# A change to a kernel

A Trainium2 kernel in raw Bass. Each change is traced through the code before it is run; then its result is given, and at the end why.

## The inputs

From the reference program:

~~~python
D_MODEL = 1024
BATCH = 1
SEQ = 512
DEPTH = 1
CHUNK = 64
N_PREV_CHUNKS = 8
HEAD_DIM = 64
N_HEADS_A = 8
REL_CLIP = 128
N_HEADS_B = 8
N_KV_B = 2
N_IDX_HEADS = 8
IDX_DIM = 64
TOPK_MAX = 256
Q_BLOCK = 128
ROPE_THETA = 500000.0
ROT_DIM = HEAD_DIM // 4
D_FF = 2816
EPS = 1e-6
WIDTH_A = N_HEADS_A * HEAD_DIM
WIDTH_B = N_HEADS_B * HEAD_DIM
WIDTH_KV_B = N_KV_B * HEAD_DIM
SPLIT_SIZES = (WIDTH_A, WIDTH_A, WIDTH_A,
               WIDTH_B, WIDTH_KV_B, WIDTH_KV_B,
               N_IDX_HEADS * IDX_DIM, IDX_DIM,
               N_IDX_HEADS,
               D_MODEL, D_MODEL)
D_IN = sum(SPLIT_SIZES)
N_MIXERS = 2
SB_HEADS = 16
SB_HEAD_DIM = D_MODEL // SB_HEADS
LRU_WIDTH = D_MODEL
LRU_BLOCKS = 16
LRU_BLOCK_W = LRU_WIDTH // LRU_BLOCKS
LRU_C = 8.0
CONV_W = 4
NORM_EPS = 1e-6
_drawn_inputs = setup_inputs
def setup_inputs(seed=0):
    out = dict(first_inputs(seed))
    for name, value in second_inputs(seed + 1).items():
        if name != "x":
            out[name + "_2"] = value
    return out
def setup_inputs(seed=0):
    import zlib
    import numpy as np
    out = dict(_drawn_inputs(seed))
    spreads = {}
    factors = {'n1_g': 4.362,
     'n2_g': 4.548,
     'rel_bias': 4.402,
     'n3_g': 6.512,
     'l0_ff1_norm_2': 6.249,
     'l0_mix_norm_2': 4.459,
     'l0_sb_q_norm_2': 8.0,
     'l0_sb_k_norm_2': 8.0,
     'l0_ff2_norm_2': 8.0}
    for name, (base, spread) in spreads.items():
        noise = np.random.default_rng([zlib.crc32(name.encode()), seed]).standard_normal(out[name].shape)
        drawn = base * np.exp(spread * noise) if base else spread * noise
        out[name] = __import__('jax').numpy.asarray(drawn.astype(out[name].dtype))
    for name, factor in factors.items():
        out[name] = (out[name] * factor).astype(out[name].dtype)
    return out
~~~

## The kernel

This version passes the check below. Parts that the changes do not touch are left out, as marked.

~~~python
import itertools
from contextlib import ExitStack
import numpy as np
import concourse.bass as bass
from concourse import mybir
F32, F32R, BF16 = mybir.dt.float32, mybir.dt.float32r, mybir.dt.bfloat16
ACT, ALU = mybir.ActivationFunctionType, mybir.AluOpType
P = 128
TOK = 512
D = 1024
DT = D // P
FT = 2816 // P
QT = TOK // P
HD = 64
# ... lines 15 to 19 left out
NSLOT = 4
# ... lines 21 to 23 left out
UK = 8
DOWN = [(0, 8), (8, 16), (16, FT)]
UP_UNITS, DOWN_UNITS = 2 * FT, len(DOWN) * DT
PROJ_UNITS, GATE_UNITS, QKV_UNITS, OUT_UNITS = 23, 3 * DT, 3 * DT, DT
PAIRS = SB_HEADS // 2
FFN_UNITS = UP_UNITS + DOWN_UNITS
# ... lines 30 to 39 left out
FFN_BASE = [U_FFN1, U_FFN2, U_FFN3, U_FFN4]
# ... lines 41 to 51 left out
ROPE = [n for n, (what, _) in enumerate(PROJ) if what in (KI, QI, KB, QB)]
VALUES = [n for n, (what, _) in enumerate(PROJ) if what in (VA, VB)]
# ... lines 54 to 89 left out
def parts(m):
    at = 0
    for n, (br, i, c) in enumerate(STEPS[m]):
        yield FIRST[m] + n, br, i, c, slice(at, at + P * (i + 1))
# ... lines 94 to 117 left out
def build(nc, ctx, weights, consts, consts_b, ropes, rel, gain_cols, head_gains, x, out):
# ... lines 119 to 134 left out
    X = place("x_sb", [P, DT, TOK])
# ... lines 136 to 138 left out
    w_hi = [place(f"w_hi{s}", [P, UK, P], F32R) for s in range(NSLOT)]
    w_lo = [place(f"w_lo{s}", [P, UK, P], F32R) for s in range(NSLOT)]
# ... lines 141 to 151 left out
    h_hi = place("h_hi", [P, FT, TOK], F32R, at)
    h_lo = place("h_lo", [P, FT, TOK], F32R, at)
    scratch = place("scratch", [P, 7, TOK], F32, at)
    sum_hi.append(place("sum2_hi", [P, TOK], F32R, [region + 2 * FT * TOK * 4 + 2 * TOK * 4]))
    sum_lo.append(place("sum2_lo", [P, TOK], F32R, [region + 2 * FT * TOK * 4]))
    at = [region]
    first_squares = place("first_squares", [P, DT, TOK], F32, at)
    to_round = place("to_round", [P, P], F32, at)
    zeros = place("zeros", [P, TOK], BF16, at)
    at = [region]
    qa = place("qa", [P, 2, TOK], F32, at)
    ka = place("ka", [P, 2, TOK], F32, at)
    va = place("va", [P, 2, QT, P], F32, at)
    bias = place("bias", [P, HEADS, TOK], F32, at)
    rope = place("rope", [P, 2, TOK], F32, at)
    qb = place("qb", [P, 4, TOK], F32, at)
    kb = place("kb", [P, TOK], F32, at)
    vb = place("vb", [P, QT, P], F32, at)
    mask = [place(f"mask{i}", [P, P * (i + 1)], F32, at) for i in range(QT)]
    at = [region + 25 * TOK * 4]
    p_t = [place("p_t", [P, 2, TOK], F32, at), scratch[:, 4:6, :]]
    v_flat = place("v_flat", [P, TOK], F32, at)
    o_hi = [place("oa_hi", [P, 4, TOK], F32R, at)]
    o_lo = [place("oa_lo", [P, 4, TOK], F32R, at)]
    over_ob = [at[0]]
    o_hi += [place("ob_hi", [P, 4, TOK], F32R, at)]
    o_lo += [place("ob_lo", [P, 4, TOK], F32R, at)]
    assert at[0] <= region + 2 * FT * TOK * 4
    p_all = place("p_all", [P, 2, QT, TOK], F32, [over_ob[0]])
    qi = place("qi", [P, 4, TOK], F32, over_ob)
    ki = place("ki", [P, TOK], F32, over_ob)
    at = [region]
    gates = place("gates", [P, 2 * DT, TOK], F32, at)
    at = [region + 12 * TOK * 4]
    m_hi = place("m_hi", [P, DT, TOK], F32R, at)
    m_lo = place("m_lo", [P, DT, TOK], F32R, at)
    def gate(j):
        return gates[:, (j + 12) % 16, :]
    wide = [P * (i + 1) for i in range(QT)]
    col = [wide[3] + wide[2], wide[3] + wide[2] + wide[0], wide[3], 0]
    long = [TOK - P * j for j in range(QT)]
    row = [0, long[0], long[0] + long[1] + long[3], long[0] + long[1]]
    turned = 3 * TOK
    SBW = sum(wide)
    at = [region]
    sb_q = [place(f"sb_q_{part}", [P, TOK], F32R, at) for part in ("hi", "lo")]
    sb_k = [place(f"sb_k_{part}", [P, TOK], F32R, at) for part in ("hi", "lo")]
    q_both = [place(f"q_both_{a}", [P, TOK], F32R, at) for a in range(2)]
    k_twice = [[place(f"k_{part}_twice_{a}", [P, TOK], F32R, at) for part in ("hi", "lo")] for a in range(2)]
    sb_v = place("sb_v", [P, QT, P], F32, at)
    so_hi = place("so_hi", [P, DT, TOK], F32R, at)
    so_lo = place("so_lo", [P, DT, TOK], F32R, at)
    sb_e = place("sb_e", [P, SBW], F32, at)
    sb_s = place("sb_s", [P, SBW], F32, at)
    sb_w = [place(f"sb_w_{a}", [P, SBW], F32, at) for a in range(2)]
    goes_on = place("goes_on", [P, SBW], F32, at)
    qk_sq = [[place(f"q_sq_{part}", [P, TOK], F32R, at) for part in ("hi", "lo")]]
    assert at[0] <= region + 2 * FT * TOK * 4
    at = [region + 2 * FT * TOK * 4 + 2 * TOK * 4]
# ... lines 211 to 217 stand in the diff
        tables_scaled plain_made rope_sined rope_cosed rope_turned rope_added
        wi_made ki_twice wt_turned wt_copied v_made v_turned v_copied
        idx_done relu_done idx_added score_ready top_found top_taken mask_ready bias_ready
        s_done s_biased p_made inv_made p_normed p_turned pt_copied pv_done o_hi_done
        o_lo_done gate_in gate_sig branch_gated merged m_hi_done m_lo_done
        qk_made qk_sq_done qk_sq_hi qk_sq_split qk_ms qk_ln qk_inv qk_normed qk_hi qk_split sv_made sv_turned sv_copied first_k goes_on_made
        z_done abs_done e_done l_done sp_done sums_done lw_done
        w_done w_turned w_copied sb_pv so_hi_done so_lo_done x_part again_done stored""".split()
    S = {name: ctx.enter_context(nc.semaphore(name)) for name in names}
    raw_landed = [ctx.enter_context(nc.semaphore(f"raw_landed{s}")) for s in range(NSLOT)]
    stacked = [ctx.enter_context(nc.semaphore(f"stacked{a}")) for a in range(2)]
    x_landed = [ctx.enter_context(nc.semaphore(f"x_landed{k}")) for k in range(DT)]
    def evacuated_1(n):
        what, t = PROJ[n]
        if n in ROPE:
            return S["rope_cosed"], ROPE.index(n) + 1
        if n in VALUES:
            return S["v_made"], VALUES.index(n) + 1
        return S["plain_made"], 2 * t + 1 + (what == KA)
    def evacuated_between(n):
        if n < len(PROJ) - PROJ_ALONE:
            return evacuated_1(PROJ_ALONE + n)
        return S["gate_in"], n + PROJ_ALONE - len(PROJ) + 1
    def unit_between(n):
        return U_PROJ + PROJ_ALONE + n
    def evacuated_2(n):
        c, t = STREAM[n]
        return (S["sv_made"], t + 1) if c == 2 else (S["qk_made"], 2 * t + c + 1)
    block = ctx.enter_context(nc.Block())
    @block.sync
    def _(sp):
        def load(u, s):
            sp.dma_start(raw[s][:, :, :], weights[u]).then_inc(raw_landed[s], 16)
        def load_next(turn, s):
            sp.wait_ge(S["lo_done"], NSLOT * turn + (s + 1 - NSLOT))
            load(NSLOT * turn + s, s)
        def load_half(u, second):
            half, landed = (slice(UK // 2, UK), raw_landed[u]) if second else (slice(0, UK // 2), S[f"half_landed_{u}"])
            sp.dma_start(raw[u][:, half, :], weights[u, :, half, :]).then_inc(landed, 16)
        def load_x(k):
            sp.dma_start(X[:, k, :], x[:, k, :]).then_inc(x_landed[k], 16)
        load_half(0, False)
        load_x(0)
        load_half(1, False)
        for k in range(1, UK // 2):
            load_x(k)
        load_half(0, True)
        load_half(1, True)
        for k in range(UK // 2, DT):
            load_x(k)
        load(2, 2)
        sp.dma_start(const[:, :, :], consts[:, 0:2]).then_inc(S["consts_in"], 16)
        sp.dma_start(to_round[:, :], consts[:, 3]).then_inc(S["to_round_in"], 16)
        load(3, 3)
        sp.dma_start(head_gain[:, 0:2], head_gains).then_inc(S["head_gains_in"], 16)
        with sp.Fori(1, U_PROJ // NSLOT) as it:
            for s in range(NSLOT):
                load_next(it, s)
        for n, (what, t) in enumerate(PROJ):
            sp.wait_ge(S["lo_done"], U_PROJ + n + 1 - NSLOT)
            s = (U_PROJ + n) % NSLOT
            sp.dma_start(raw[s][:, :, :], weights[U_PROJ + STORED[what] + t]).then_inc(raw_landed[s], 16)
        for u in range(U_GATE, AGAIN):
            sp.wait_ge(S["lo_done"], u + 1 - NSLOT)
            load(u, u % NSLOT)
        with sp.Fori(AGAIN // NSLOT, U_QKV // NSLOT) as it:
            for s in range(NSLOT):
                load_next(it, s)
        def stack(t):
            order = [(0, 0), (1, 0), (0, 1), (1, 1)] if t == 0 else [(0, 0), (0, 1), (1, 0), (1, 1)]
            for c, a in order:
                part = (sb_q, sb_k)[c]
# ... lines 290 to 293 left out
                rows = slice(HD * a, HD * a + HD)
                for e, ready in ((0, S["qk_hi"]), (1, S["qk_split"])):
                    sp.wait_ge(ready, 2 * t + c + 1)
                    for half in (e,) if c == 0 else (1,) if t == a == 0 else range(2):
                        to = slice(HD * half, HD * half + HD)
                        dst = q_both[a] if c == 0 else k_twice[a][e]
                        sp.dma_start(dst[to, :].bitcast(F32), part[e][rows, :].bitcast(F32)).then_inc(stacked[a], 16)
        for u in range(U_QKV // NSLOT * NSLOT, U_FFN4):
# ... lines 302 to 304 left out
            sp.wait_ge(S["lo_done"], u + 1 - NSLOT)
# ... lines 306 to 316 left out
        with sp.Fori(U_FFN4 // NSLOT, UNITS // NSLOT) as it:
            for s in range(NSLOT):
                sp.wait_ge(S["lo_done"], NSLOT * it + (s + 1 - NSLOT))
                load(NSLOT * it + (s - 1), s)
        for n in range(DT - 1):
            sp.wait_ge(S["x_updated"], DT * FFN_RES[3] + n + 1)
            sp.dma_start(out[:, n, :], X[:, n, :]).then_inc(S["stored"], 16)
        for e in range(2):
            sp.wait_ge(S["x_updated"], DT * FFN_RES[3] + DT + e)
            half = slice(TOK // 2 * e, TOK // 2 * (e + 1))
            sp.dma_start(out[:, DT - 1, half], X[:, DT - 1, half]).then_inc(S["stored"], 16)
        sp.wait_ge(S["stored"], 16 * (DT + 1))
    @block.gpsimd
    def _(pool):
        def rest(turn, s):
            pool.wait_ge(S["hi_done"], NSLOT * turn + (s + 1))
            nc.gpsimd.tensor_tensor(w_lo[s][:, :, :], raw[s][:, :, :], w_hi[s][:, :, :].bitcast(F32),
                                    ALU.subtract).then_inc(S["lo_done"], 1)
        pool.wait_ge(S["lo_done"], NSLOT)
        pool.wait_ge(S["sum_lo_done"], SUMS[S_START])
        with pool.Fori(1, U_QKV // NSLOT) as it:
            for s in range(NSLOT):
                rest(it, s)
# ... lines 340 to 348 left out
        with pool.Fori(U_FFN4 // NSLOT, UNITS // NSLOT) as it:
            for s in range(NSLOT):
                rest(it, s)
# ... lines 352 to 354 left out
    def _(pe):
        def unit(u, s, outs, tiles, before=None, start=True, stop=True, part=None):
            k0, k1 = part or (0, len(tiles))
            if k0 == 0:
                pe.wait_ge(S["lo_done"], u + 1)
            for k in range(k0, k1):
                hi, lo = tiles[k]
                if before:
                    before(k)
                opens = start and (k == 0 or outs[k] != outs[k - 1])
                ends = stop and (k == len(tiles) - 1 or outs[k] != outs[k + 1])
                to = PS[:, outs[k], :]
                pe.matmul(to, w_hi[s][:, k, :], hi, start=opens, stop=False)
                pe.matmul(to, w_hi[s][:, k, :], lo, start=False, stop=False)
                last = pe.matmul(to, w_lo[s][:, k, :], hi, start=False, stop=ends)
            if k1 == len(tiles):
                last.then_inc(S["unit_done"], 1)
# ... lines 372 to 384 left out
            def before(k):
                if k == mean_at(stat):
                    mean_square(stat)
                    if stat == S_FINAL:
                        pe.wait_ge(S["sum_lo_done"], SUMS[stat] + 1)
                        pe.matmul(PS[:, 5, :], mean_all_r[:, :], sum_hi[1][:, :], start=True, stop=False)
                        pe.matmul(PS[:, 5, :], mean_all_r[:, :], sum_lo[1][:, :], start=False, stop=True)\
                          .then_inc(S["ms2_done"], 1)
                pe.wait_ge(S["xn_lo_done"], DT * t + k + 1)
            return before
        def bank_left(residuals, bank):
            at = LAST_BANK.index(bank) if residuals == FFN_RES[3] else DT - 4 + bank
            pe.wait_ge(S["x_updated"], DT * (residuals - 1) + at + 1)
        def first_two():
            for k in range(DT):
                hi, lo = xn[k]
                for u in range(2):
                    if k == 0:
                        pe.wait_ge(S["half_hi_done"], u + 1)
                    elif k == UK // 2:
                        pe.wait_ge(S["lo_done"], u + 1)
                    pe.wait_ge(S["xn_hi_done"], k + 1)
                    pe.matmul(PS[:, u, :], w_hi[u][:, k, :], hi, start=(k == 0), stop=False)
                    if k == 0:
                        pe.wait_ge(S["half_lo_done"], u + 1)
                    pe.matmul(PS[:, u, :], w_lo[u][:, k, :], hi, start=False, stop=False)
                    pe.wait_ge(S["xn_lo_done"], k + 1)
                    last = pe.matmul(PS[:, u, :], w_hi[u][:, k, :], lo, start=False, stop=(k == DT - 1))
                    if k == DT - 1:
                        last.then_inc(S["unit_done"], 1)
        def ffn_up(n):
            def tile(F, j, bank=None):
                u = FFN_BASE[n] + 2 * F
                for g in range(2):
                    if n and isinstance(F, int):
                        bank_left(FFN_RES[n], 2 * j + g)
                    unit(u + g, (FFN_BASE[n] + 2 * j + g) % NSLOT, [(2 * j if bank is None else bank) + g] * UK, xn)
            def first_tile():
                waits = first_unit_waits(FFN_INPUT[n], FFN_STAT[n])
                for g, k0, k1 in ((0, 0, UK - 1), (1, 0, 1), (0, UK - 1, UK), (1, 1, UK)):
                    if k0 == 0:
                        bank_left(FFN_RES[n], g)
                    u = FFN_BASE[n] + g
                    unit(u, u % NSLOT, [g] * UK, xn, waits if g == 0 else None, part=(k0, k1))
            def first_mean(k):
                if k == 5:
                    mean_square(S_START)
            if n:
                first_tile()
                tile(1, 1)
            else:
                first_two()
                unit(2, 2, [2] * UK, xn)
                unit(3, 3, [3] * UK, xn, first_mean)
                tile(2, 0, BANK_OF_2)
                pe.wait_ge(S["up_scaled"], 2)
                tile(3, 1)
            with pe.Fori(1 if n else 2, FT // 2) as it:
# ... lines 443 to 449 stand in the diff
                    for c, (k0, k1) in enumerate(kinds):
                        n_u = 4 * len(kinds)
                        at_unit = j * len(kinds) + c
# ... lines 453 to 460 stand in the diff
                    pe.wait_ge(S["h_lo_done"], FT * n + FT - 1)
                if k == FT - 1:
                    pe.wait_ge(S["h_lo_done"], FT * n + FT)
# ... lines 464 to 470 stand in the diff
                pe.wait_ge(S["ki_twice"], 16)
            pe.wait_ge(S["rope_added"], t + 2)
            if p == 1:
                pe.wait_ge(S["wt_copied"], 1)
            if p == 2:
                pe.wait_ge(*evacuated_1(2))
                pe.wait_ge(*evacuated_1(3))
            if p >= 3:
                pe.wait_ge(S["relu_done"], 2 * p - 4)
            for a in range(2):
                rows = slice(HD * a, HD * a + HD)
                pe.matmul(PS[:, index_bank(p) + a, 0:P * (i + 1)], qi[rows, t, P * i:P * (i + 1)],
                          ki[rows, 0:P * (i + 1)], start=True, stop=True).then_inc(S["idx_done"], 1)
        def projection_1():
            order = [(n, k) for n in range(PROJ_ALONE) for k in range(UK)]
            order[UK - 1:UK + 1] = [(1, 0), (0, UK - 1)]
            for n, k in order:
                u = U_PROJ + n
                if k == 0 and n < 4:
                    bank_left(FFN_RES[0] + 1, n)
                elif k == 0:
                    pe.wait_ge(*evacuated_1(n - 4 if n < 6 else n - 2))
                unit(u, u % NSLOT, [alone_bank(n)] * UK, xn, first_unit_waits(T_FFN1, S_FFN1) if n == 0 else None,
                     part=(k, k + 1))
                if (n, k) == (2, 2):
                    pe.wait_ge(S["wi_made"], 1)
                    for i in range(QT):
                        last = pe.transpose(PS[:, 6, 8 * i:8 * i + 8],
                                            scratch[HD:HD + HEADS, 6, P * i:P * (i + 1)],
                                            ident[HD:HD + HEADS, HD:HD + HEADS])
                    last.then_inc(S["wt_turned"], 1)
                for p, at in enumerate(INDEX_AT):
                    if (n, k) == at:
                        index_scores(p)
        def turn_values_1(n):
            v = VALUES.index(n)
            pe.wait_ge(S["v_made"], v + 1)
            for i in range(QT):
                last = pe.transpose(PS[:, 7, P * i:P * (i + 1)], v_flat[:, P * i:P * (i + 1)], ident)
            last.then_inc(S["v_turned"], 1)
        def between(t):
            for g in range(filled(t - 1), filled(t)):
                n, k = divmod(g, UK)
                u = unit_between(n)
                if k == 0 and n >= 2:
                    pe.wait_ge(*evacuated_between(n - 2))
                elif k == 0:
                    pe.wait_ge(*evacuated_1(PROJ_ALONE + n - 2))
                unit(u, u % NSLOT, [2 + n % 2] * UK, xn, part=(k, k + 1))
        def scores(m):
            for n, br, i, c, cols in parts(m):
                q, k = ((qa, ka[:, c % 2, :]), (qb, kb))[br]
                if br == 0 and m % 3 == 0:
                    pe.wait_ge(S["plain_made"], 2 * c + 2)
                if br == 1 and i == 0:
                    pe.wait_ge(S["rope_added"], 7 + (c | 1))
                if m and n == FIRST[m]:
                    pe.wait_ge(S["s_biased"], 2 * n)
                for a in range(2):
                    rows = slice(HD * a, HD * a + HD)
# ... lines 531 to 533 left out
        def turn_weights(n):
            for a in range(2):
# ... lines 536 to 538 left out
                for j in range(width(n) // P):
                    last = pe.transpose(PS[:, 6 + a, P * j:P * (j + 1)],
                                        scratch[:, 2 * (n % 2) + a, P * j:P * (j + 1)], ident)
                last.then_inc(S["p_turned"], 1)
        def weigh_branch_a(c):
# ... lines 544 to 547 left out
            for j in range(QT):
                for a in range(2):
                    d = slice(HD * a, HD * a + HD)
                    last = pe.matmul(PS[d, c % 2, P * j:TOK], va[:, c % 2, j, d], p_all[:, a, j, P * j:TOK],
                                     start=(j == 0), stop=True, skip_group_check=True)
            last.then_inc(S["pv_done"], 1)
        def weigh_values(n):
# ... lines 555 to 561 left out
            both = [(step, *part) for step in (n - 1, n) for part in parts(step)]
            for step, _, br, i, c, part in both:
# ... lines 564 to 567 left out
                for j in range(i + 1):
                    for a in range(2):
                        h = HEADS_OF[br][c][a]
                        cols, to = slice(HD * a, HD * a + HD), slice(HD * (h % 2), HD * (h % 2) + HD)
                        at, turned_at = P * (h // 2), part.start + P * j
                        last = pe.matmul(PS[to, group % 2, at:at + P], vb[:, j, cols],
                                         p_t[step % 2][:, a, turned_at:turned_at + P], start=(j == 0), stop=(j == i))
            last.then_inc(S["pv_done"], 1)
# ... lines 576 to 592 left out
        def merge():
# ... lines 594 to 598 left out
            for n in range(DT):
# ... lines 600 to 602 left out
                unit(u, u % NSLOT, [b] * 4 + [b + 1] * 4, o, last_group if n == 0 else None)
        def mixer_out_1():
            pe.wait_ge(S["gate_in"], 2 * DT)
            pe.wait_ge(S["merged"], DT - 1)
            residual(U_OUT, [(0, DT)], [(m_hi[:, k, :], m_lo[:, k, :]) for k in range(DT)],
                     lambda k: pe.wait_ge(S["m_lo_done"], k + 1), S["x_updated"], DT * MIX_RES[0])
        def project(k0, k1):
            order = [*range(k0, k1)]
            if k0 == 0:
                order[UK - 1:UK + 1] = [UK, UK - 1]
            for g in order:
# ... lines 614 to 616 left out
                unit(U_QKV + n, (U_QKV + n) % NSLOT, [6 + n % 2] * UK, xn,
                     first_unit_waits(T_FFN3, S_FFN3) if n == 0 else None, part=(k, k + 1))
# ... lines 619 to 627 left out
        def turn_values(t):
            pe.wait_ge(S["sv_made"], t + 1)
            pe.wait_ge(S["w_copied"], 2 * t + 1)
            for i in range(QT):
                last = pe.transpose(PS[:, 4, P * i:P * (i + 1)], scratch[:, 6, P * i:P * (i + 1)], ident)
            last.then_inc(S["sv_turned"], 1)
        def stick_scores(h):
# ... lines 635 to 640 left out
            for i in (3, 2, 0, 1):
                for part in k_twice[a]:
                    last = pe.matmul(ps_flat[:, col[i]:col[i] + wide[i]], q_both[a][:, P * i:P * (i + 1)],
                                     part[:, 0:wide[i]], start=(i > 0 and part is k_twice[a][0]),
                                     stop=(part is k_twice[a][1]), skip_group_check=True)
            last.then_inc(S["z_done"], 1)
        def turn_sticks(h, base):
# ... lines 648 to 659 left out
            for i in range(QT):
                for j in range(i + 1):
                    to = base + row[j] + P * (i - j)
                    last = pe.transpose(ps_flat[:, to:to + P], sb_s[:, col[i] + P * j:col[i] + P * (j + 1)], ident)
            last.then_inc(S["w_turned"], 1)
        def weigh(t):
# ... lines 666 to 671 left out
            for j in range(QT):
                for a in range(2):
                    d = slice(HD * a, HD * a + HD)
                    last = pe.matmul(PS[d, 5, P * j:TOK], sb_v[:, j, d], sb_w[a][:, row[j]:row[j] + long[j]],
                                     start=(j == 0), stop=True, skip_group_check=True)
            last.then_inc(S["sb_pv"], 1)
        so = [(so_hi[:, k, :], so_lo[:, k, :]) for k in range(DT)]
        def out_part(n, k0, k1):
            whole = OUT_FIRST[n] if n < 4 else DT
            unit(U_QKV + OUT_AT[n], (U_QKV + OUT_AT[n]) % NSLOT, [OUT_BANK[n]] * whole, so[:whole],
                 lambda k: pe.wait_ge(S["so_lo_done"], k + 1), part=(k0, k1))
        def again(n, e):
            u = U_QKV + AT_AGAIN
            if n == e == 0:
                pe.wait_ge(S["lo_done"], u + 1)
            i, k = PIECES[n][e]
            pe.wait_ge(S["so_lo_done"], k + 1)
            to, (hi, lo) = PS[:, AGAIN_BANK[n], :], so[k]
            ends = e == len(PIECES[n]) - 1
            pe.matmul(to, w_hi[u % NSLOT][:, i, :], hi, start=(e == 0), stop=False)
            pe.matmul(to, w_hi[u % NSLOT][:, i, :], lo, start=False, stop=False)
            last = pe.matmul(to, w_lo[u % NSLOT][:, i, :], hi, start=False, stop=ends)
            if n == 3:
                last.then_inc(S["unit_done"], 1)
            elif ends:
                last.then_inc(S["again_done"], 1)
# ... lines 698 to 795 left out
    def _(act):
        def copy(dst, src):
            return nc.scalar.activation(dst, src, ACT.Copy)
        def round_weights(u, s, turn):
            act.wait_ge(raw_landed[s], 16 * turn + 16)
            if not (isinstance(u, int) and u < NSLOT):
                act.wait_ge(S["unit_done"], u + (1 - NSLOT))
            copy(w_hi[s][:, :, :], raw[s][:, :, :]).then_inc(S["hi_done"], 1)
# ... lines 804 to 806 left out
        def ahead_in_loop(it, per, u0, j):
            v = u0 + j + AHEAD
            round_weights(per * it + v, v % NSLOT, (per // NSLOT) * it + v // NSLOT)
# ... lines 810 to 830 left out
        def first_square(k):
            nc.scalar.activation(first_squares[:, k, :], X[:, k, :], ACT.Square).then_inc(S["sq_done"], 1)
        def square(k, b, stat, n_before):
            if not isinstance(n_before, int) or n_before >= 2:
                act.wait_ge(S["ssq_done"], n_before + (DT * stat - 1))
            nc.scalar.activation(scratch[:, 4 + b, :], X[:, k, :], ACT.Square).then_inc(S["sq_done"], 1)
            if stat == S_FINAL:
                act.wait_ge(S["ssq2_done"], n_before)
                nc.scalar.activation(scratch[:, 1, :], X[:, k, :], ACT.Square,
                                     scale=gains[:, G_FINAL, bass.ds(k, 1)]).then_inc(S["sq2_done"], 1)
        def round_input(k, t):
            nc.scalar.activation(xn_hi[:, k, :], X[:, k, :], ACT.Copy, scale=gains[:, t, bass.ds(k, 1)])\
              .then_inc(S["xn_hi_done"], 1)
        def ffn_up(n):
            def tile(F, j, first=False):
                u = FFN_BASE[n] + 2 * F if isinstance(F, int) else None
# ... lines 847 to 862 left out
                f = FT * n + F if isinstance(F, int) else F + FT * n
# ... lines 864 to 866 left out
                copy(h_hi[:, F, :], scratch[:, 2 + j, :]).then_inc(S["h_hi_done"], 1)
# ... lines 868 to 872 left out
            with act.Fori(1 if n else 2, FT // 2) as it:
                for j in range(2):
                    ahead_in_loop(it, 4, FFN_BASE[n], 2 * j)
                    ahead_in_loop(it, 4, FFN_BASE[n], 2 * j + 1)
                    tile(2 * it + j, j)
        def residual(u0, per, r, t, stat):
            with act.Fori(0, 2) as it:
                for j in range(4):
                    for c in range(per):
                        ahead_in_loop(it, 4 * per, u0, j * per + c)
                    tail(4 * it + j, j % 2, r, t, stat)
# ... lines 884 to 887 left out
        def projection_1():
            act.wait_ge(S["unit_done"], U_PROJ)
            act.dma_start(rope[:, :, :], ropes).then_inc(S["rope_in"], 16)
            runs = bass.AP(rel.tensor, 1, [[1, P], [rel.shape[1], HEADS], [1, TOK]])
            act.dma_start(bias[:, :, :], runs).then_inc(S["bias_in"], 16)
# ... lines 893 to 923 left out
        def copy_turned(m):
# ... lines 925 to 933 left out
            for a in range(2):
                act.wait_ge(S["p_turned"], 2 * m - 1 + a)
                if br == 0:
                    for _, _, i, _, cols in parts(m - 1):
                        last = copy(p_all[:, a, 0:i + 1, P * i:P * (i + 1)],
                                    PS[:, 6 + a, cols].rearrange("p (j n) -> p j n", n=P))
                else:
                    last = copy(p_t[(m - 1) % 2][:, a, 0:width(m - 1)], PS[:, 6 + a, 0:width(m - 1)])
                last.then_inc(S["pt_copied"], 1)
        def attention_1():
            for m in range(LAST_STEP + 1):
# ... lines 945 to 952 left out
                if m < len(STEPS):
                    for n, _, _, _, cols in parts(m):
                        for a in range(2):
                            p = scratch[:, 2 * (m % 2) + a, cols]
                            one = slice(2 * n + a, 2 * n + a + 1)
# ... lines 958 to 1060 left out
        act.dma_start(gains[:, :, :], gain_cols).then_inc(S["gains_in"], 16)
        def round_half(u, second):
            half = slice(UK // 2, UK) if second else slice(0, UK // 2)
            act.wait_ge(*((raw_landed[u], 16) if second else (S[f"half_landed_{u}"], 16)))
            copy(w_hi[u][:, half, :], raw[u][:, half, :]).then_inc(S["hi_done" if second else "half_hi_done"], 1)
        round_half(0, False)
        act.wait_ge(S["gains_in"], 16)
# ... lines 1068 to 1080 left out
        act.wait_ge(S["cols_ready"], 2)
        ffn_up(0)
        residual(FFN_BASE[0] + UP_UNITS, len(DOWN), FFN_RES[0], T_FFN1, S_FFN1)
# ... lines 1084 to 1086 left out
        residual(U_OUT, 1, MIX_RES[0], T_MIX1, S_MIX1)
        ffn_up(1)
        residual(FFN_BASE[1] + UP_UNITS, len(DOWN), FFN_RES[1], T_FINAL, S_FINAL)
        ffn_up(2)
        residual(FFN_BASE[2] + UP_UNITS, len(DOWN), FFN_RES[2], T_FFN3, S_FFN3)
        mixer_2()
        ffn_up(3)
        for u in range(FFN_BASE[3] + UP_UNITS, UNITS):
            ahead(u)
    @block.vector
    def _(dve):
# ... lines 1098 to 1108 left out
        def split_sums(stat):
            for e, whole in enumerate((ssq[:, :], scratch[:, 0, :])[:2 if stat == S_FINAL else 1]):
# ... lines 1111 to 1125 left out
        def split_input(k, t):
            dve.wait_ge(S["xn_hi_done"], k + (DT * t + 1))
            nc.vector.scalar_tensor_tensor(xn_lo[:, k, :], X[:, k, :], gains[:, t, bass.ds(k, 1)],
                                           xn_hi[:, k, :].bitcast(F32), ALU.mult, ALU.subtract)\
                .then_inc(S["xn_lo_done"], 1)
        def ffn_up(n):
            def tile(F, j, bank=None):
                u, f = 2 * F + FFN_BASE[n], F + FT * n
                gate, up = (PS[:, (2 * j if bank is None else bank) + g, :] for g in range(2))
                dve.wait_ge(S["unit_done"], u + 1)
                multiply(scratch[:, j, :], gate, rstd[:, :]).then_inc(S["gate_scaled"], 1)
                dve.wait_ge(S["unit_done"], u + 2)
# ... lines 1138 to 1142 left out
                nc.vector.tensor_tensor(h_lo[:, F, :], scratch[:, 2 + j, :], h_hi[:, F, :].bitcast(F32),
# ... lines 1144 to 1152 left out
            if n == 2:
                for k in range(DT):
                    scale_two(X[:, k, :], X[:, k, :], gains[:, G_FINAL, k:k + 1], scratch[:, 6, :])\
# ... lines 1156 to 1160 left out
            with dve.Fori(1 if n else 2, FT // 2) as it:
                for j in range(2):
                    tile(2 * it + j, j)
# ... lines 1164 to 1176 left out
        def residual(u0, per, factor, r, t, stat):
            if stat is not None:
                zero_ssq(stat)
            if stat == S_FINAL:
                nc.vector.memset(scratch[:, 0, :], 0.0).then_inc(S["ssq2_zeroed"], 1)
                dve.wait_ge(S["ssq2_zeroed"], 1)
            with dve.Fori(0, 2) as it:
                for j in range(4):
                    update(4 * it + j, j, 4 * per * it + (u0 + per * (j + 1)), factor, r, t, stat, j % 2)
            if stat in SUMS:
                split_sums(stat)
        def update(k, bank, units, factor, r, t, stat, b):
            dve.wait_ge(S["unit_done"], units)
            nc.vector.scalar_tensor_tensor(X[:, k, :], PS[:, bank, :], factor, X[:, k, :],
# ... lines 1191 to 1198 left out
        def evacuate_1(n):
# ... lines 1200 to 1202 left out
            dve.wait_ge(S["unit_done"], U_PROJ + n + 1)
            if what == KI:
                r = slice(HD, HD + HEADS)
# ... lines 1206 to 1217 left out
        def turn_by_angle(n, bank, factor):
            what, t = PROJ[n]
            k = ROPE.index(n)
            rows = slice(0, HD if what == KI else P)
# ... lines 1222 to 1235 left out
        def projection_1():
            reciprocal_rms(S_FFN1)
            nc.vector.memset(mask[0][:, :], 0.0).then_inc(S["mask_ready"], 1)
            dve.wait_ge(S["rope_in"], 16)
# ... lines 1240 to 1251 left out
            dve.wait_ge(S["bias_in"], 16)
# ... lines 1253 to 1287 left out
        def leave(n):
            if n < len(PROJ) - PROJ_ALONE:
                evacuate_1(PROJ_ALONE + n)
            else:
                j = n + PROJ_ALONE - len(PROJ)
                dve.wait_ge(S["unit_done"], unit_between(n) + 1)
# ... lines 1294 to 1309 left out
        def normalise(m):
            sums = slice(2 * FIRST[m], 2 * FIRST[m + 1])
# ... lines 1312 to 1321 left out
        def split_group(g):
            dve.wait_ge(S["o_hi_done"], g + 1)
            if g < QT:
                dst, hi, src = o_lo[0][:, g, :], o_hi[0][:, g, :], PS[:, g % 2, :]
            else:
                dst, hi = (part[1][:, :, P * (g - QT):P * (g - QT + 1)] for part in (o_lo, o_hi))
                src = PS[:, g % 2, :].rearrange("p (c n) -> p c n", c=4)
            nc.vector.tensor_tensor(dst, src, hi.bitcast(F32), ALU.subtract).then_inc(S["o_lo_done"], 1)
# ... lines 1330 to 1351 left out
        def merge():
            for n in range(DT):
                b = 4 * (n % 2)
                dve.wait_ge(S["unit_done"], U_GATE + 2 * DT + n + 1)
# ... lines 1356 to 1364 left out
        def mixer_2():
            def make(t, c):
                n = STREAM.index((c, t))
                dve.wait_ge(S["unit_done"], U_QKV + n + 1)
# ... lines 1369 to 1385 left out
            def head_norm(t, c):
                dve.wait_ge(S["qk_inv"], 2 * t + c + 1)
                hi, lo = (part[:, :] for part in (sb_q, sb_k)[c])
# ... lines 1389 to 1395 left out
                nc.vector.tensor_copy(hi, full).then_inc(S["qk_hi"], 1)
                dve.wait_ge(S["qk_hi"], 2 * t + c + 1)
                nc.vector.tensor_tensor(lo, full, hi.bitcast(F32), ALU.subtract).then_inc(S["qk_split"], 1)
# ... lines 1399 to 1403 left out
            def sums_from_the_end(h):
# ... lines 1405 to 1407 left out
                for i in (3, 2, 0, 1):
                    e, s, g = (part[:, col[i]:col[i] + wide[i]][:, ::-1] for part in (sb_e, sb_s, goes_on))
# ... lines 1410 to 1417 left out
            def add_first_part(n):
                dve.wait_ge(S["unit_done"], U_QKV + OUT_AT[n] + 1)
                nc.vector.tensor_tensor(X[:, n, :], PS[:, OUT_BANK[n], :], X[:, n, :], ALU.add)\
# ... lines 1421 to 1435 left out
            dve.wait_ge(S["cols_ready"], 3)
# ... lines 1437 to 1483 left out
                    make(t + 1, 2)
                else:
                    add_first_part(3)
            copy_sticks(SB_HEADS - 1, 0)
            split_out(PAIRS - 1)
            for k in range(4):
                update(k, LAST_BANK[k], update_from(k), 1.0, MIX_RES[1], T_MIX2, None, k % 2)
            for k in range(4):
                tail(k, k % 2, T_MIX2, S_MIX2)
            for k in range(4, DT):
                update(k, LAST_BANK[k], update_from(k), 1.0, MIX_RES[1], T_MIX2, S_MIX2, k % 2)
            split_sums(S_MIX2)
        nc.vector.memset(zeros[:, :], 0.0).then_inc(S["zeros_made"], 1)
        nc.vector.memset(eps_col[:, :], EPS).then_inc(S["cols_ready"], 1)
        nc.vector.memset(one_col[:, :], 1.0).then_inc(S["cols_ready"], 1)
        zero_ssq(S_START)
        def first_rest(u):
            dve.wait_ge(S["hi_done"], u + 1)
            nc.vector.tensor_tensor(w_lo[u][:, :, :], raw[u][:, :, :], w_hi[u][:, :, :].bitcast(F32), ALU.subtract)\
                .then_inc(S["lo_done"], 1)
        def half_rest(u, second):
            half = slice(UK // 2, UK) if second else slice(0, UK // 2)
            dve.wait_ge(S["hi_done" if second else "half_hi_done"], u + 1)
            nc.vector.tensor_tensor(w_lo[u][:, half, :], raw[u][:, half, :], w_hi[u][:, half, :].bitcast(F32),
                                    ALU.subtract).then_inc(S["lo_done" if second else "half_lo_done"], 1)
        half_rest(0, False)
        dve.wait_ge(S["gains_in"], 16)
        for k in range(DT):
            if k == UK // 2:
                half_rest(0, True)
                half_rest(1, True)
            split_input(k, T_START)
            if k == 0:
                half_rest(1, False)
        first_rest(2)
        for k in range(DT):
            if k == 4:
                first_rest(3)
            add_square(k, first_squares[:, k, :], S_START)
        dve.wait_ge(S["consts_in"], 16)
        nc.vector.tensor_copy(mean_all_r[:, :], mean_all).then_inc(S["mean_r_made"], 1)
        dve.wait_ge(S["ssq_done"], DT)
        split_sums(S_START)
        dve.wait_ge(S["to_round_in"], 16)
        nc.vector.tensor_copy(mean_head_r[:, :], to_round[:, :])
        dve.wait_ge(S["head_gains_in"], 16)
        nc.vector.tensor_scalar(head_gain[:, 2:3], head_gain[:, 0:1], HD ** -0.5, None, ALU.mult)
        multiply(gains[:, T_FINAL, :], gains[:, T_FINAL, :], gains[:, G_FINAL, :])
        nc.vector.tensor_copy(head_gain[:, 3:4], head_gain[:, 1:2]).then_inc(S["cols_ready"], 1)
        ffn_up(0)
        residual(FFN_BASE[0] + UP_UNITS, len(DOWN), 0.5, FFN_RES[0], T_FFN1, S_FFN1)
        projection_1()
        attention_1()
        merge()
        residual(U_OUT, 1, 1.0, MIX_RES[0], T_MIX1, S_MIX1)
        ffn_up(1)
        residual(FFN_BASE[1] + UP_UNITS, len(DOWN), 0.5, FFN_RES[1], T_FINAL, S_FINAL)
        ffn_up(2)
        residual(FFN_BASE[2] + UP_UNITS, len(DOWN), 0.5, FFN_RES[2], T_FFN3, S_FFN3)
# ... lines 1543 to 1552 stand in the diff
def mean_bank(stat):
    return 5 if stat == S_FFN3 else 4
def alone_bank(n):
    return n if n < 4 else n % 2
def index_bank(p):
    return (4, 6, 2)[p % 3]
def index_in(n):
    return [p for p, (unit, _) in enumerate(INDEX_AT) if unit == n]
def _units(w, width=P):
    k, n = w.shape
    return w.reshape(k // P, P, n // P, P).transpose(2, 1, 0, 3)
def _ffn_units(w_in, w_out):
    up = _units(w_in).reshape(2, FT, P, UK, P).transpose(1, 0, 2, 3, 4).reshape(UP_UNITS, P, UK, P)
    down = np.pad(_units(w_out), ((0, 0), (0, 0), (0, len(DOWN) * UK - FT), (0, 0)))
    down = down.reshape(DT, P, len(DOWN), UK, P).transpose(0, 2, 1, 3, 4).reshape(DOWN_UNITS, P, UK, P)
    return [up, down]
def _mixer_units(w_in, w_a, w_b, w_out):
    width = HEADS * HD
    cut = np.cumsum([width, width, width, width, 2 * HD, 2 * HD, width, HD, HEADS, D])
    qa, ka, va, qb, kb, vb, qi, ki, wi, ga, gb = np.split(w_in, cut, axis=1)
    qb = qb.reshape(D, 2, 4, HD).transpose(0, 2, 1, 3).reshape(D, width)
    ki = np.pad(np.concatenate([ki, wi], axis=1), ((0, 0), (0, P - HD - HEADS)))
    proj = [_units(np.ascontiguousarray(w)) for w in (ki, qi, qa, ka, va, kb, vb, qb)]
    both = np.concatenate([_units(w_a), _units(w_b)], axis=2)
    gate = np.stack([_units(np.ascontiguousarray(ga)), _units(np.ascontiguousarray(gb))], axis=1)
    return proj + [gate.reshape(2 * DT, P, UK, P), both, _units(w_out)]
def _constants():
    rows, cols = np.arange(P)[:, None], np.arange(P)[None, :]
    head = (rows // HD == cols // HD)
    rot = HD // 4
    d = np.arange(P) % HD
    partner = np.where(d < rot // 2, np.arange(P) + rot // 2, np.arange(P) - rot // 2)
    swap = (rows == partner[None, :]) & (d < rot)[None, :]
    upto = rows >= cols
    consts = np.stack([rows == cols, np.full((P, P), 1.0 / D), swap, head / HD, -1.0 * upto,
                       np.full((P, P), -1.0)], axis=1).astype(np.float32)
    freq = np.power(np.float32(500000.0), -np.arange(0, rot, 2, dtype=np.float32) / np.float32(rot))
    ang = np.arange(TOK, dtype=np.float32)[None, :] * freq.astype(np.float32)[:, None]
    cos, sin = np.ones((P, TOK), np.float32), np.zeros((P, TOK), np.float32)
    for p in range(P):
        if d[p] < rot:
            cos[p] = np.cos(ang[d[p] % (rot // 2)])
            sin[p] = np.sin(ang[d[p] % (rot // 2)]) * (-1.0 if d[p] < rot // 2 else 1.0)
    return consts, np.stack([rows == cols, FAR * upto], axis=1), np.stack([cos, sin], axis=1)
def kernel(**inputs):
    import ml_dtypes
    import concourse.bacc as bacc
    from concourse.bass_utils import run_bass_kernel_spmd
    i = {name: np.asarray(value) for name, value in inputs.items()}
    streams = _ffn_units(i["ffn1_w_in"][0], i["ffn1_w_out"][0])
    streams += _mixer_units(i["w_in"][0], i["w_branch_a"][0], i["w_branch_b"][0], i["w_out"][0])
    streams += _ffn_units(i["ffn2_w_in"][0], i["ffn2_w_out"][0])
    streams += _ffn_units(i["l0_ff1_w_in_2"], i["l0_ff1_w_out_2"])
    qkv = _units(i["l0_sb_w_qkv_2"]).reshape(3, DT, P, UK, P).transpose(1, 0, 2, 3, 4)
    streams += [qkv.reshape(QKV_UNITS, P, UK, P), _units(i["l0_sb_w_o_2"])]
    streams += _ffn_units(i["l0_ff2_w_in_2"], i["l0_ff2_w_out_2"])
    gain = np.stack([i["n1_g"][0], i["n2_g"][0], i["n3_g"][0], i["l0_ff1_norm_2"], i["l0_mix_norm_2"],
                     i["l0_ff2_norm_2"], i["nf_g"]])
# ... lines 1611 to 1632 left out
~~~

## The check

Each version is built for the chip and then run in the instruction-level simulator with its race detector on. The run must end, and the outputs must be finite and agree with the reference within bounds. A version can fail by a data race, a semaphore race, a deadlock, NaN or inf, wrong values, a read of memory that it has not written, or a refusal by the build. The simulator fills memory that was never written with NaN and refuses most reads of bytes that still belong to an earlier tile. The race detector takes semaphore waits and drains, with what follows from them, as order. Queue order serves between TensorE's matmuls and transposes, except in the row-tile case below; on another engine it does not order a compute instruction's write after an earlier compute instruction's read, whatever the distance. It also counts as data races, when nothing orders them, two engines on one PSUM bank and 32-partition quadrant, reads included; two matmuls from different row tiles of one tiling mode into one bank and quadrant; and two Pool instructions in which different Q7 cores both read or both write the same 16 partitions, the cores being counted from each operand's start partition. A wait on an engine's compute instruction covers its earlier compute instructions. Most reads of SBUF or PSUM bytes last written under another tensor's name are refused, padding included.

## Change 1, to the kernel above

~~~diff
--- before.py
+++ after.py
@@ -211,7 +211,7 @@
     qk_sq += [[place(f"k_sq_{part}", [P, TOK], F32R, at) for part in ("hi", "lo")]]
     PS = ctx.enter_context(nc.psum_tensor("ps", [P, 8, TOK], F32))
     ps_flat = PS[:, :, :].rearrange("p b n -> p (b n)")
-    names = """hi_done lo_done half_landed_0 half_landed_1 half_hi_done half_lo_done unit_done consts_in to_round_in gains_in head_gains_in rope_in bias_in cols_ready
+    names = """hi_done lo_done first_half half_landed_0 half_landed_1 half_hi_done half_lo_done unit_done consts_in to_round_in gains_in head_gains_in rope_in bias_in cols_ready
         x_updated x_normed sq_done zeros_made ssq_zeroed ssq_done sum_hi_done sum_lo_done mean_r_made ms_done rms_done rstd_ready
         sq2_done ssq2_zeroed ssq2_done ms2_done r1_made m2_scaled rms2_done r2_made
         xn_hi_done xn_lo_done gate_scaled silu_done up_scaled h_made h_hi_done h_lo_done
@@ -443,7 +443,7 @@
                 for j in range(2):
                     pe.wait_ge(S["up_scaled"], 2 * it + (FT * n + j - 1))
                     tile(2 * it + j, j)
-        def residual(u0, kinds, tiles, ready, freed, freed0):
+        def residual(u0, kinds, tiles, ready, freed, freed0, by_halves=False):
             def body(it):
                 for j in range(4):
                     pe.wait_ge(freed, 4 * it + (freed0 + j - 3))
@@ -453,8 +453,36 @@
                         unit(n_u * it + (u0 + at_unit), (u0 + at_unit) % NSLOT, [j] * (k1 - k0), tiles[k0:k1],
                              (lambda k, k0=k0: ready(k0 + k)) if j == 0 else None,
                              start=(c == 0), stop=(c == len(kinds) - 1))
-            with pe.Fori(0, 2) as it:
+            if not by_halves:
+                with pe.Fori(0, 2) as it:
+                    body(it)
+                return
+            with pe.Fori(0, 1) as it:
                 body(it)
+            for j in range(3):
+                pe.wait_ge(freed, freed0 + j + 1)
+                for c, (k0, k1) in enumerate(kinds):
+                    u = u0 + (4 + j) * len(kinds) + c
+                    unit(u, u % NSLOT, [j] * (k1 - k0), tiles[k0:k1], start=(c == 0), stop=(c == len(kinds) - 1))
+            pe.wait_ge(freed, freed0 + 4)
+            for half in (slice(0, TOK // 2), slice(TOK // 2, TOK)):
+                second = half.start > 0
+                for c, (k0, k1) in enumerate(kinds):
+                    u = u0 + 7 * len(kinds) + c
+                    s = u % NSLOT
+                    if not second:
+                        pe.wait_ge(S["lo_done"], u + 1)
+                    to = PS[:, 3 + second, half]
+                    for k in range(k0, k1):
+                        hi, lo = (part[:, half] for part in tiles[k])
+                        pe.matmul(to, w_hi[s][:, k - k0, :], hi, start=(k == 0), stop=False, skip_group_check=True)
+                        pe.matmul(to, w_hi[s][:, k - k0, :], lo, start=False, stop=False, skip_group_check=True)
+                        last = pe.matmul(to, w_lo[s][:, k - k0, :], hi, start=False, stop=(k == kinds[-1][1] - 1),
+                                         skip_group_check=True)
+                    if second:
+                        last.then_inc(S["unit_done"], 1)
+                if not second:
+                    last.then_inc(S["first_half"], 1)
         def ffn_down(n):
             def ready(k):
                 if k == 0:
@@ -464,7 +492,7 @@
             pe.wait_ge(S["h_made"], FT * n + FT - 1)
             freed, freed0 = (S["x_updated"], DT * FFN_RES[n]) if n else (S["ssq_done"], DT * S_FFN1)
             residual(FFN_BASE[n] + UP_UNITS, DOWN,
-                     [(h_hi[:, k, :], h_lo[:, k, :]) for k in range(FT)], ready, freed, freed0)
+                     [(h_hi[:, k, :], h_lo[:, k, :]) for k in range(FT)], ready, freed, freed0, by_halves=(n == 3))
         def index_scores(p):
             t, i = INDEX[p]
             if p == 0:
@@ -1543,10 +1571,13 @@
         mixer_2()
         ffn_up(3)
         for k in range(DT):
-            dve.wait_ge(S["unit_done"], FFN_BASE[3] + UP_UNITS + len(DOWN) * (k + 1))
             halves = [slice(0, TOK)] if k < DT - 1 else [slice(0, TOK // 2), slice(TOK // 2, TOK)]
             for part in halves:
-                nc.vector.scalar_tensor_tensor(X[:, k, part], PS[:, k % 4, part], 0.5, X[:, k, part],
+                if k == DT - 1 and part.start == 0:
+                    dve.wait_ge(S["first_half"], 1)
+                else:
+                    dve.wait_ge(S["unit_done"], FFN_BASE[3] + UP_UNITS + len(DOWN) * (k + 1))
+                nc.vector.scalar_tensor_tensor(X[:, k, part], PS[:, k % 4 + (part.start > 0), part], 0.5, X[:, k, part],
                                                ALU.mult, ALU.add).then_inc(S["x_updated"], 1)
 def mean_at(stat):
     return {S_FFN1: 6, S_FFN3: 5}.get(stat, DT - 1)
~~~

### Trace

1. The hunks, in order.
- Names: a new semaphore `first_half`.
- TensorE `residual`: a new flag `by_halves`.
- TensorE `residual` body: with the flag, `Fori(0, 1)` for output tiles 0 to 3, static code for tiles 4 to 6 in banks 0 to 2, and tile 7 in two token halves into `PS[:, 3 + second, half]`. Touches banks 3 and 4, the four slots of `w_hi`/`w_lo`, `lo_done`, `unit_done`, `first_half`, `x_updated`.
- `ffn_down`: `by_halves=(n == 3)`.
- VectorE final loop: the wait moves inside the halves loop; tile 7's first half waits on `first_half`; its second half reads bank `k % 4 + 1`.

2. Numbers. `len(DOWN)` is 3, `FT` is 22, u0 = `FFN_BASE[3] + 44`. The last load loop is `sp.Fori(U_FFN4 // NSLOT, UNITS // NSLOT)` over whole turns of four; call u0 mod 4 = r. Tile 7 uses units u0+21, u0+22, u0+23, the last three of the stream, in slots r+1, r+2, r+3 mod 4: three distinct slots.

3. Tiles 4 to 6. The old loop at `it = 1` waited `freed >= 4 + freed0 + j - 3 = freed0 + j + 1`; the new line is `pe.wait_ge(freed, freed0 + j + 1)`. The old unit was `12*it + u0 + 3j + c` = u0 + 12 + 3j + c; the new `u0 + (4 + j) * 3 + c` equals it. The old slot `(u0 + at_unit) % NSLOT` equals `u % NSLOT` because 12 is a multiple of 4. For j = 0: units u0+12..14, bank 0, wait freed0+1, which is VectorE's update of tile 0 out of bank 0. For j = 2: units u0+18..20, bank 2, wait freed0+3. These agree.

4. The dropped `ready`. Did tile 4 need it? `ready(k)` waits on `h_lo_done` at fixed counts such as `FT * n + FT`, which do not depend on `it`. The loop with `it = 0`, `j == 0` already takes those waits on the same engine, so the later reads of `h_hi`, `h_lo` come after them.

5. Weight slots held for two passes. Is a slot overwritten between the first and second half? `round_weights` for unit v writes `w_hi[s]` after `unit_done >= v - 3`. No unit follows u0+23, so the slots of u0+21..23 get no later write from it. In the other direction, the first half needs `lo_done >= u + 1` for all three units while `unit_done` stands at u0+21 (tiles 0 to 6 finished). Unit u0+21 needs `unit_done >= u0+18`, u0+22 needs u0+19, u0+23 needs u0+20. All are met at u0+21. The load `sp.wait_ge(S["lo_done"], NSLOT * it + (s + 1 - NSLOT))` and Pool's `hi_done` wait depend on no later unit. ScalarE's `ahead(u)` is left out; the `AHEAD` form `ahead_in_loop` goes through `round_weights`. No cycle arises from the later `unit_done` increments.

6. `unit_done` counts. The first half adds none; the second half adds one per c, `if second: last.then_inc(S["unit_done"], 1)`, three in all, reaching u0+24. VectorE's last wait is `FFN_BASE[3] + UP_UNITS + 3 * 8` = u0+24. It is met by the last matmul of the second half. For k = 0..6 the waits are u0+3(k+1), unchanged. In the first half only the last matmul of c = 2 carries `first_half`, one increment and one wait at 1, from one engine.

7. Accumulation flags. `start=(k == 0)` opens each half once, with k running 0..21 over the three chunks; `stop` comes at `k == kinds[-1][1] - 1` = 21 on the third matmul. Weight index `k - k0` runs 0..7, 0..7, 0..5, within `UK`. The Trainium skill, "PSUM — Partial Sum Buffer", states that a first matmul clears the written bits over its whole 2 KiB bank, not the data. The first half opens bank 3, the second bank 4, so neither group clears the other's bits. Each group is 256 fp32 columns in one bank, 128 partitions; the operands are F32R slices of SBUF tiles, of the kind `unit` uses, and the output is fp32 PSUM.

8. Bank 3, first half. Tile 3 was read from bank 3 by VectorE's update number 4; `pe.wait_ge(freed, freed0 + 4)` stands before the first write. VectorE then reads `PS[:, 3, 0:256]` after `first_half >= 1`, which is attached to the last matmul into it. TensorE at that time writes bank 4, a different bank, so the bank and quadrant rule is kept. Columns 256..511 of bank 3 are not read again.

9. Bank 4, second half. `3 + True` is 4 on TensorE; on VectorE `7 % 4 + 1` is 4, columns 256..511 on both sides. The read follows `unit_done >= u0+24`. Who used bank 4 last? `mean_bank(stat)` gives 4 for every statistic but `S_FFN3`, so `mean_square(S_MIX2)` writes it during `first_tile` of `ffn_up(3)`, and the reader turns it into `rstd`. Earlier uses include `turn_values`, the turned sticks in `ps_flat` and possibly `LAST_BANK`. Is the new write ordered after those reads? The reader of the mean is in lines left out. The printed chain: VectorE's `tile` does `multiply(scratch[:, j, :], gate, rstd[:, :])` in `ffn_up(3)`, so `rstd` is made from bank 4 before it; VectorE's final updates follow in its queue, and TensorE waits on `x_updated >= freed0 + 4`. A wait on that instruction covers VectorE's earlier ones, including its `LAST_BANK` updates and `copy_sticks`, and what they waited on. ScalarE's earlier reads are covered through `h_lo_done`, which follows `h_hi_done`, a ScalarE increment later than all of `mixer_2`. If ScalarE reads the mean, `rstd` depends on that read, and the same chain orders it. After `ffn_up(3)` ScalarE only runs `ahead(u)`, which copies weights in SBUF. Bank 4 is free by the wait at freed0+4.

10. VectorE neighbours and stores. The two half updates write disjoint columns of `X[:, 7, :]`, as before, and `x_updated` counts 7 + 2 increments as before. The stores wait at `DT * FFN_RES[3] + DT + e`, for e = 0 after the first half and e = 1 after the second. The first-half store reads columns 0..255 while VectorE writes 256..511: disjoint bytes. TensorE reads `h_hi`/`h_lo`, not `X`, in the second half. The removed whole-tile wait for k = 7 is replaced by the two waits of steps 6 and 8.

11. Semaphore count. One is added to a list of about a hundred names plus 14 others; the Trainium skill, "Trainium Architecture — The Big Picture", gives 256 per NeuronCore. A one-trip `Fori(0, 1)` runs `body` with `it = 0`; the Trainium skill does not say how the builder treats such a loop.

12. Weighing. Counts, slots and accumulation flags agree on both sides, and no wait is left unmet. The riskiest new access is TensorE's write to bank 4, closed by `pe.wait_ge(freed, freed0 + 4)` together with the `h_lo_done` waits; the early read of bank 3 is closed by `dve.wait_ge(S["first_half"], 1)`. The remaining doubt lies in the unprinted lines and the one-trip loop. The forecast is a pass.

Verdict before the run: it passes the check (chance of passing: 85 in 100).

### Result

The version passed the check. It also gave the right result on a Trainium2 chip.

## Why change 1 passed

A near version failed with a data race:

~~~text
PsumBankConflict: PSUM bank conflict (core 0): DVE READ(ps) and the earlier PE WRITE(ps) both use PSUM bank 3, partitions 0-31, and nothing orders them: the earlier instruction is PE instruction #9268 and engine DVE is only synchronized with PE instructions through #9249.
Prior Instruction I-6839 :  PE Matmult out=[dt.float32@ps_set+1792:[[4096, 128], [1, 256]]] in=[dt.float32r@h_hi_76_set+3328:[[11264, 128], [1, 256]], dt.float32r@w_hi1_62_set+768:[[1024, 128], [1, 128]]] start_tensor_calc=False stop_tensor_calc=False tile_size=(128, 128) tile_position=(0, 0) 
[cut]
~~~

From that version to this one:

~~~diff
--- before.py
+++ after.py
@@ -473,5 +473,5 @@
                     if not second:
                         pe.wait_ge(S["lo_done"], u + 1)
-                    to = PS[:, 3, half]
+                    to = PS[:, 3 + second, half]
                     for k in range(k0, k1):
                         hi, lo = (part[:, half] for part in tiles[k])
@@ -1578,5 +1578,5 @@
                 else:
                     dve.wait_ge(S["unit_done"], FFN_BASE[3] + UP_UNITS + len(DOWN) * (k + 1))
-                nc.vector.scalar_tensor_tensor(X[:, k, part], PS[:, k % 4, part], 0.5, X[:, k, part],
+                nc.vector.scalar_tensor_tensor(X[:, k, part], PS[:, k % 4 + (part.start > 0), part], 0.5, X[:, k, part],
                                                ALU.mult, ALU.add).then_inc(S["x_updated"], 1)
 def mean_at(stat):
~~~

The weak place is tile 7, where VectorE reads the first token half while TensorE still accumulates the second. `dve.wait_ge(S["first_half"], 1)` covers only the first half's matmuls. What keeps the read safe is `to = PS[:, 3 + second, half]`, matched by `PS[:, k % 4 + (part.start > 0), part]`: the second half goes to bank 4.

The near version had `PS[:, 3, half]` for both halves. Its message names a DVE read and an unordered PE write on bank 3, partitions 0-31. The write I-6839 starts at `ps_set+1792` with 256 columns: 3 × 512 + 256, the second half of bank 3, fed from `h_hi` at 3328 = 6 × 512 + 256. The DVE instruction is cut from the message, but it is the first-half update, columns 0..255: DVE is synchronized through PE instruction #9249, and #9268 is 19 instructions later, which is where the first matmul of k = 6 stands in the second half (6 × 3 + 1). So #9249 is the matmul that carries `first_half`. The bytes are disjoint, but the rule goes by bank and quadrant, as the message says. The Trainium skill, "PSUM — Partial Sum Buffer", agrees: two engines there at once raise a collision error even on different columns. The kernel before the change kept both halves in bank 3, protected by the wait on `unit_done` for the whole tile.

Bank 4 is free because `pe.wait_ge(freed, freed0 + 4)` covers VectorE's earlier reads and what VectorE waited on before them; the order after any ScalarE read of that bank runs through lines that are left out. The chip run gave the right result.

The trace in hindsight. The forecast was right. Step 8 decided it: VectorE reads bank 3 after `first_half` while TensorE writes bank 4, the very overlap on which the near version failed. Step 9 closed the reuse of bank 4.

Steps 5 and 9 rested partly on left-out lines: the body of `ahead(u)`, the reader of the mean in bank 4, and the wait that puts `h_lo_done` after `h_hi_done`. Step 2 took tile 7's units as the last of the stream without the printed constants. The simulator pass settles these orders for the checker and shows that the one-trip `Fori(0, 1)` of step 11 builds and runs.

To carry over. When one PSUM output tile is split by columns so that VectorE can read the first part while TensorE still accumulates the rest, check that the parts lie in different banks on both the writing and the reading line, since disjoint columns of one bank and quadrant still collide. Then check that a wait orders the newly used bank after its last reader.
